# A change to a kernel

A Trainium2 kernel in Tile for eight cores. Each change is traced through the code before it is run; then its result is given, and at the end why.

## The inputs

From the reference program:

~~~python
D_MODEL = 1024
BATCH = 1
SEQ = 1024
DEPTH = 1
HEAD_DIM = 64
RET_HEADS = 8
DSA_HEADS = 8
RET_WIDTH = RET_HEADS * HEAD_DIM
DSA_WIDTH = DSA_HEADS * HEAD_DIM
MIX_WIDTH = RET_WIDTH + DSA_WIDTH
IDX_HEADS = 8
IDX_DIM = 64
TOPK_MAX = 256
RET_CHUNK = 128
Q_BLOCK = 128
D_FF = 2816
CONV_WIDTH = 3
ROPE_THETA = 10000.0
EPS = 1e-6
IN_SIZES = (RET_WIDTH, RET_WIDTH, RET_WIDTH, RET_WIDTH,
            DSA_WIDTH, HEAD_DIM, HEAD_DIM,
            IDX_HEADS * IDX_DIM, IDX_DIM, IDX_HEADS)
IN_WIDTH = 4 * RET_WIDTH + DSA_WIDTH + 2 * HEAD_DIM + IDX_HEADS * IDX_DIM + IDX_DIM + IDX_HEADS
kernel_name = "hymba_retention_dsa_convglu_sandwich"
_drawn_inputs = setup_float32
def setup_float32(seed: int = 0) -> dict:
    key = jax.random.key(0)
    ks = jax.random.split(key, 11)
    f32 = jnp.float32
    nrm = lambda k, shape, scale: jax.random.normal(k, shape, f32) * scale
    gain = lambda k: 1.0 + 0.02 * jax.random.normal(k, (DEPTH, D_MODEL), f32)
    return {
        "x": jax.random.normal(ks[0], (BATCH, SEQ, D_MODEL), f32),
        "mix_norm_pre": gain(ks[1]),
        "mix_norm_post": gain(ks[2]),
        "w_in": nrm(ks[3], (DEPTH, D_MODEL, IN_WIDTH), D_MODEL ** -0.5),
        "w_out": nrm(ks[4], (DEPTH, MIX_WIDTH, D_MODEL), MIX_WIDTH ** -0.5),
        "ffn_norm_pre": gain(ks[5]),
        "ffn_norm_post": gain(ks[6]),
        "w_up": nrm(ks[7], (DEPTH, D_MODEL, 2 * D_FF), D_MODEL ** -0.5),
        "conv_w": nrm(ks[8], (DEPTH, CONV_WIDTH, 2 * D_FF), CONV_WIDTH ** -0.5),
        "conv_b": nrm(ks[9], (DEPTH, 2 * D_FF), 0.01),
        "w_down": nrm(ks[10], (DEPTH, D_FF, D_MODEL), D_FF ** -0.5),
    }
def setup_float32(seed=0):
    import zlib
    import numpy as np
    out = dict(_drawn_inputs(seed))
    spreads = {}
    factors = {'mix_norm_post': 3.387, 'ffn_norm_pre': 3.242, 'ffn_norm_post': 4.76, 'conv_b': 6.842}
    for name, (base, spread) in spreads.items():
        noise = np.random.default_rng([zlib.crc32(name.encode()), seed]).standard_normal(out[name].shape)
        drawn = base * np.exp(spread * noise) if base else spread * noise
        out[name] = __import__('jax').numpy.asarray(drawn.astype(out[name].dtype))
    for name, factor in factors.items():
        out[name] = (out[name] * factor).astype(out[name].dtype)
    return out
def setup_inputs():
    return {k: jnp.asarray(v).astype(jnp.bfloat16) for k, v in setup_float32(0).items()}
~~~

## The kernel

This version passes the check below. Parts that the changes do not touch are left out, as marked.

~~~python
import contextlib
import numpy as np
import ml_dtypes
import concourse.bass as bass
from concourse import mybir
from concourse.replica_groups import PhysicalAddress, get_dma_mask_from_physical, logical_to_physical_core_id
BF = mybir.dt.bfloat16
F16 = mybir.dt.float16
F32 = mybir.dt.float32
ALU = mybir.AluOpType
ACT = mybir.ActivationFunctionType
PSUM = bass.MemoryType.PSUM
GROUP = [list(range(8))]
ROUNDS = 7
HALF = -512.0
NEG = -1e30
HIDDEN = -6e4
C_COS, C_SIN, C_POS, C_BRK, C_CAP, C_EI, C_GS, C_W = 0, 32, 64, 65, 67, 68, 84, 92
C_COC = C_W + 15 * ROUNDS
C_SIC, C_XI, C_KAP, C_UP, C_DN, C_MSK, C_END = C_COC + 32, C_COC + 64, C_COC + 72, C_COC + 80, C_COC + 84, C_COC + 88, C_COC + 95
UNITS = (((7, 0, 512, 0), (7, 512, 512, 512)), ((0, 0, 128, 0), (6, 0, 384, 128), (6, 384, 512, 512)),
         ((1, 0, 256, 0), (5, 0, 256, 256), (5, 256, 512, 512)), ((2, 0, 384, 0), (4, 0, 128, 384), (4, 128, 512, 512)),
         ((3, 0, 512, 0),))
SPANS = (((7, 0, 1024),), ((0, 0, 128), (6, 128, 896)), ((1, 0, 256), (5, 256, 768)), ((2, 0, 384), (4, 384, 640)), ((3, 0, 512),))
SLOT = {7: 0, 0: 1, 6: 2, 1: 3, 5: 4, 2: 5, 4: 6, 3: 7}
def input_shard_spec():
    return {"x": (None, ("core_a", "core_b", "hbm"), None)}
# ... lines 28 to 64 left out
def root_of(arm):
    first = arm.logical - arm.logical % 8
    phys = logical_to_physical_core_id(first, arm.node_id_4)
    return PhysicalAddress.from_phys(phys, node_id=arm.node_id_4)
def eight(src, dst):
    mask, n = get_dma_mask_from_physical(src, dst), 0
    for b in range(16):
        if mask >> b & 1:
            n += 1
            if n > 8:
                mask &= ~(1 << b)
    return mask
def kernel(tc, ins, outs):
    nc = tc.nc
    out = outs[0]
    PE, V, A, G, S = nc.tensor, nc.vector, nc.scalar, nc.gpsimd, nc.sync
# ... lines 81 to 83 left out
    def after(inst, earlier, cls=mybir.DependencyClass.Sync):
        tc.add_manual_dep(inst.ins, earlier.ins.name,
                          mybir.DependencyInfo(cls, mybir.DependencyReason.DATA), reason="bulk loads in turn")
    bulk_q = []
    def bulk(o, i, behind=None):
        d = S.dma_start(out=o, in_=i)
        if len(bulk_q) >= 3:
            after(d, bulk_q[-3])
        if behind is not None:
            after(d, behind)
        bulk_q.append(d)
        return d
    ORD = {mybir.EngineType.PE, mybir.EngineType.Activation, mybir.EngineType.DVE, mybir.EngineType.SP, mybir.EngineType.Pool}
    with contextlib.ExitStack() as es:
        cst = es.enter_context(tc.tile_pool(name="cst", bufs=1))
        wk = es.enter_context(tc.tile_pool(name="wk", bufs=1))
        at_cm = tc.tile_pool(name="at", bufs=1)
        at = at_cm.__enter__()
        ps_cm = tc.tile_pool(name="ps", bufs=1, space=PSUM)
# ... lines 103 to 105 left out
        def big():
            return ps.tile([128, 1024], F32, name="big", tag="big", bufs=2)
        def sm(dt=F32):
            return ps.tile([128, 512] if dt == F32 else [128, 1024], dt, name="sm", tag="sm", bufs=4)
        A.preload_act_table_set("natural_log_exp_and_others")
        xc = at.tile([128, 1024], BF, name="xc")
        S.dma_start(out=xc[:], in_=ins["x"][0])
        w_in = ins["w_in"][0].rearrange("(k p) c -> p k c", p=128)
        wi = wk.tile([128, 8, 3272], BF, name="wi", tag="wbig")
        bulk(wi[:, :, 3200:3272], w_in[:, :, 3200:3272])
        xb = wk.tile([128, 1024], BF, name="xb")
# ... lines 117 to 124 left out
        gb = cst.tile([128, 3, 1024], BF, name="gb")
        g8 = cst.tile([8, 128], BF, name="g8")
        A.dma_start(out=g8[:], in_=ins["mix_norm_pre"][0].rearrange("(k p) -> k p", p=128))
        idh = cst.tile([128, 128], F16, name="idh")
        A.dma_start(out=idh[:], in_=idh_d[:, :])
        tab = cst.tile([128, C_END], F32, name="tab")
        S.dma_start(out=tab[:], in_=tab_d[bass.ds(pid * 128, 128), :])
        pida = A.partition_id()
        for c0 in (2688, 2944):
            bulk(wi[:, :, c0:c0 + 256], w_in[:, :, c0:c0 + 256])
        eps6 = cst.tile([128, 3], F32, name="eps6")
# ... lines 136 to 138 left out
        fz = at.tile([128, 512], BF, name="fz")
        V.memset(fz[:], 0.0)
        iqT = at.tile([128, 8, 8, 16], F16, name="iqT", tag="iqs0")
        wg = at.tile([128, 1152], F16, name="wg", tag="wg")
        ev1 = at.tile([128, 8, 128], F16, name="ev1")
        V.memset(iqT[64:128], 0.0)
        V.memset(ev1[64:128], 0.0)
        V.memset(wg[:], 0.0)
        def warm(n, lhs, rhs):
            f = sm()
            for _ in range(n):
                PE.matmul(f[:], lhs, rhs, start=True, stop=True)
        def rstd(ss, n, k, name):
            t = wk.tile([128, k], F32, name=name + "a")
            A.activation(t[:], ss, ACT.Ln, scale=1.0 / n, bias=eps6[:, 0:1])
            r = wk.tile([128, k], F32, name=name + "r")
            last = A.activation(r[:], t[:], ACT.Exp, scale=-0.5)
            return r, last
        def root(r, a, b):
            A.activation(r, a, ACT.Ln, bias=b)
            return A.activation(r, r, ACT.Exp, scale=-0.5)
        def t4(src, k0):
            p = sm(F16)
            for k in range(4):
                PE.transpose(p[:, k * 128:(k + 1) * 128], src[:, (k0 + k) * 128:(k0 + k + 1) * 128], idh[:])
            return p[:, 0:512].rearrange("p (k r) -> p k r", k=4)
        warm(7, fz[:, 0:128], fz[:])
        junk = at.tile([128, 1024], BF, name="junk", tag="pr", bufs=2)
        ss0 = at.tile([128, 2], F32, name="ss0")
        r0 = wk.tile([128, 2], F32, name="r0")
        gT = at.tile([128, 8], F32, name="gT")
# ... lines 170 to 174 left out
        xs = at.tile([128, 1024], F16, name="xs", tag="t2b", bufs=2)
        hTc = at.tile([128, 8, 128], F16, name="hTc")
        for c in range(2):
            V.tensor_scalar(xs[:, c * 512:(c + 1) * 512], xc[:, c * 512:(c + 1) * 512], r0[:, 0:1], None, ALU.mult)
        def turn_c(c):
            V.tensor_tensor(hTc[:, 4 * c:4 * c + 4, :], pc_[c], gT[:, 4 * c:4 * c + 4].unsqueeze(2).to_broadcast([128, 4, 128]), ALU.mult)
# ... lines 181 to 184 left out
        iot = at.tile([128, 1024], F32, name="iot", tag="t4", bufs=3)
        G.iota(iot[:], [[1, 1024]], base=0, channel_multiplier=0, allow_small_or_imprecise_dtypes=True)
        iotp = at.tile([128, 128], F32, name="iotp")
        G.iota(iotp[:], [[1, 128]], base=0, channel_multiplier=-1, allow_small_or_imprecise_dtypes=True)
        maskb = at.tile([128, 1024], BF, name="maskb", tag="mb")
        c01 = cst.tile([128, 128], F16, name="c01")
        xs2 = at.tile([128, 1024], F16, name="xs2", tag="t2b", bufs=2)
        hTs = at.tile([128, 8, 128], F16, name="hTs")
# ... lines 193 to 195 left out
        warm(2, fz[:, 0:128], fz[:])
        def proj(dst, c0, n, h=None):
            h = hTs if h is None else h
            for k in range(8):
                PE.matmul(dst, h[:, k, :], wi[:, k, c0:c0 + n], start=(k == 0), stop=(k == 7))
        tabs = (tab[:, C_COS:C_COS + 32], tab[:, C_SIN:C_SIN + 32])
        tabc = (tab[:, C_COC:C_COC + 32], tab[:, C_SIC:C_SIC + 32])
        def rope_mul(E, src, H, name, tag, bufs, cs, between=lambda: None):
            t1 = at.tile([128, H, 2, 32], F32, name=name + "t1", tag=tag, bufs=bufs)
            t2 = at.tile([128, H, 2, 32], F32, name=name + "t2", tag=tag, bufs=bufs)
            for t, tb in ((t1, cs[0]), (t2, cs[1])):
                tb = tb.unsqueeze(1).unsqueeze(1) if len(tb.shape) == 2 else tb.unsqueeze(2)
                E.tensor_tensor(t[:], src, tb.to_broadcast([128, H, 2, 32]), ALU.mult)
                if t is t1:
                    between()
            return t1[:], t2[:]
        def rope_add(E, dst, t12, between=lambda: None):
            t1, t2 = t12
            E.tensor_tensor(dst[:, :, 0:32], t1[:, :, 0], t2[:, :, 1], ALU.subtract)
            between()
            E.tensor_tensor(dst[:, :, 32:64], t1[:, :, 1], t2[:, :, 0], ALU.add)
        def halves(p):
            return p.rearrange("p (h t d) -> p h t d", t=2, d=32)
        def heads(p):
            return p[:, 0:512].rearrange("p (h d) -> p h d", h=8)
# ... lines 221 to 225 left out
        ks2 = at.tile([128, 2, 64], F16, name="ks2")
        V.tensor_tensor(hTs[:, 4:8, :], ph[1], gT[:, 4:8].unsqueeze(2).to_broadcast([128, 4, 128]), ALU.mult)
        rope_add(V, ks2[:, 0:1], rope_mul(V, halves(pk[:, 0:64]), 1, "kr", "t2k", 3, tabc))
        pay = at.tile([128, 192], F16, name="pay")
        pay1 = at.tile([64, 128], F16, name="pay1")
        pq = [sm()]
        proj(pq[0][:, 0:256], 2688, 256)
        pkt = sm(F16)
        PE.transpose(pkt[0:64, 0:128], ks2[:, 0], idh[:])
        payw = A.copy(pay1[:], pkt[0:64, 0:128])
        ev = at.tile([128, 8, 192], F16, name="ev")
        with tc.collective(replica_groups=GROUP, shared_outs=[ev1[0:64]], sems=1) as cc:
            (recv,) = cc.sems
            inc = cc.remote_dma_broadcast_einops(ev1[0:64], pay1[:], remote_sem=recv, repeat="R p f -> S p R f")
            cc.wait_inc(recv, inc, acquire=[ev1[0:64]])
        rtab = []
        for w, col in ((0, C_XI), (1, C_KAP)):
            cs = []
            for a in range(2):
                t = at.tile([128, 8, 32], F32, name=f"rtab{w}{a}")
                G.tensor_tensor(t[:], tabc[a].unsqueeze(1).to_broadcast([128, 8, 32]),
                                tab[:, col:col + 8].unsqueeze(2).to_broadcast([128, 8, 32]), ALU.mult)
                cs.append(t[:])
            rtab.append(cs)
        rep = at.tile([128, 8, 8, 16], BF, name="rep")
        G.tensor_copy(rep[:], idh[:].rearrange("p (g i) -> p g i", g=8).unsqueeze(2).to_broadcast([128, 8, 8, 16]))
        bulk(wi[:, :, 2560:2688], w_in[:, :, 2560:2688], behind=payw)
        for i, c0 in enumerate((512, 768, 2048, 2304, 1024, 1280, 0, 256, 1536, 1792)):
            bulk(wi[:, :, c0:c0 + 256], w_in[:, :, c0:c0 + 256])
        wo = cst.tile([128, 8, 1024], BF, name="wo")
        w_out = ins["w_out"][0].rearrange("(k p) c -> p k c", p=128)
        for k in range(0, 8, 2):
            bulk(wo[:, k:k + 2], w_out[:, k:k + 2])
        for i, nm in ((1, "mix_norm_post"), (2, "ffn_norm_pre"), (3, "ffn_norm_post")):
            S.dma_start(out=gb[:, i - 1], in_=ins[nm][0:1, :].to_broadcast([128, 1024]))
        idb = cst.tile([128, 128], BF, name="idb")
        S.dma_start(out=idb[:], in_=idb_d[:, :])
        cA = cst.tile([88, 128], BF, name="cA")
        S.dma_start(out=cA[0:44, :], in_=ins["conv_b"][0].rearrange("(t p) -> t p", p=128))
        S.dma_start(out=cA[44:88, :], in_=ins["conv_w"][0, 2].rearrange("(t p) -> t p", p=128))
        cB = cst.tile([88, 128], BF, name="cB")
        S.dma_start(out=cB[:], in_=ins["conv_w"][0, 0:2].rearrange("j (t p) -> (j t) p", p=128))
        w_up = ins["w_up"][0].rearrange("(k p) c -> p k c", p=128)
        w_dn = ins["w_down"][0].rearrange("(k p) c -> p k c", p=128)
        NCH = 11
        wus = [None] * NCH
        def load_up(ci, pool, behind=None):
            tgu = pool.tile([128, 2, 8, 256], BF, name=f"wu{ci}", tag=f"wu{ci}")
            for gu in range(2):
                c0 = 2816 * gu + ci * 256
                bulk(tgu[:, gu], w_up[:, :, c0:c0 + 256], behind=behind)
            wus[ci] = tgu
        NRES = 4
        for ci in range(NRES - 2):
            load_up(ci, cst)
        CC = at.tile([128, ROUNDS, 5], F32, name="CC")
        G.memset(CC[:], 1.0)
        prev = at.tile([128, 4, 128], F16, name="prev")
        G.memset(prev[:], 0.0)
        dgm = at.tile([128, 7, 128], F16, name="dgm")
        G.tensor_tensor(dgm[:], idh[:].unsqueeze(1).to_broadcast([128, 7, 128]),
                        tab[:, C_MSK:C_MSK + 7].unsqueeze(2).to_broadcast([128, 7, 128]), ALU.mult)
        aqT = at.tile([128, 8, 8, 16], F16, name="aqT")
        G.memset(aqT[0:64], 0.0)
        def pe_t2(src, j0):
            p = sm(F16)
            for j in range(2):
                PE.transpose(p[:, j * 128:(j + 1) * 128], src[:, 2 * (j0 + j):2 * (j0 + j) + 2].rearrange("p a b -> p (a b)"), idh[:])
            return p[:, 0:256].rearrange("p (j r) -> p j r", j=2)
        def pe_t4(src):
            p = sm(F16)
            for j in range(4):
                PE.transpose(p[:, j * 128:(j + 1) * 128], src[:, 2 * j:2 * j + 2].rearrange("p a b -> p (a b)"), idh[:])
            return p[:, 0:512].rearrange("p (j r) -> p j r", j=4)
        piw = sm()
        proj(piw[:, 0:8], 3264, 8)
        pq.append(sm())
        proj(pq[1][:, 0:256], 2944, 256)
        iws = at.tile([128, 8], F32, name="iws")
        wmx = at.tile([128, 1], F32, name="wmx")
        def weights_max():
            V.tensor_reduce(wmx[:], iws[:], mybir.AxisListType.X, ALU.max, apply_absolute_value=True)
        def weights_scale():
            V.tensor_scalar(wmx[:], wmx[:], 128.0, 1e-20, ALU.mult, ALU.add)
            V.tensor_copy(gs[:], tab[:, C_GS:C_GS + 8])
            V.reciprocal(wmx[:], wmx[:])
        ei = tab[:, C_EI:C_EI + 16].unsqueeze(1).to_broadcast([128, 8, 16])
        gs = at.tile([128, 8], F16, name="gs")
        lw = at.tile([128, 8, 16], F16, name="lw", tag="t2k", bufs=3)
        iqs = at.tile([128, 8, 64], F16, name="iqs", tag="iqr")
        def half_mul(c, between=lambda: None):
            return rope_mul(V, halves(pq[c][:, 0:256]), 4, f"qr{c}", "t1k", 4, tabs, between)
        def half_add(c, t12):
            rope_add(V, iqs[:, 4 * c:4 * c + 4], t12, weights_max if c == 0 else lambda: None)
        def half_turn(c):
            p = sm(F16)
            for h in range(4):
                PE.transpose(p[0:64, h * 128:(h + 1) * 128], iqs[:, 4 * c + h], idh[:])
            (A.copy if c == 0 else V.tensor_copy)(iqT[0:64].rearrange("p g h i -> p h g i")[:, 4 * c:4 * c + 4],
                                                  p[0:64, 0:512].rearrange("p (h g i) -> p h g i", h=4, g=8))
        rqs = at.tile([128, 16, 64], F16, name="rqs")
        rv = at.tile([128, 8, 64], F16, name="rv")
        rg = at.tile([128, 512], F32, name="rg", tag="t2b", bufs=2)
        eg = at.tile([128, 512], F32, name="eg")
        spay = at.tile([128, 4, 64], BF, name="spay")
        sev = at.tile([128, 8, 4, 64], BF, name="sev")
        rT = at.tile([128, 2, 4, 128], F16, name="rT")
        sc0 = at.tile([128, 8, 128], F16, name="sc0", tag="iqs0")
        rosr = at.tile([128, 8, 64], F16, name="rosr")
        of = at.tile([128, 8, 64], F32, name="of", tag="t2b", bufs=2)
        st = {}
        def project(c0, h=hTc):
            p = sm()
            proj(p[:], c0, 512, h)
            return p
        def side(w, p):
            rf = at.tile([128, 512], F32, name="rf", tag="rf", bufs=2)
            A.copy(rf[:], p[:])
            rope_add(G, rqs[:, 8 * w:8 * w + 8], rope_mul(G, halves(rf[:]), 8, f"rr{w}", "t2k", 3, rtab[w]))
        def step_ak():
            p = sm()
            proj(p[:, 0:128], 2560, 128, hTc)
            rf = at.tile([128, 64], F32, name="rfk")
            A.copy(rf[:], p[:, 0:64])
            A.copy(pay[:, 128:192], p[:, 64:128])
            rope_add(G, ks2[:, 1:2], rope_mul(G, halves(rf[:]), 1, "akr", "t2k", 3, tabc))
        def step_akT(p):
            A.copy(pay[:, 0:128], p[:, 0:128])
            with tc.collective(replica_groups=GROUP, shared_outs=[ev[:]], sems=1) as cc:
                (recv,) = cc.sems
                inc = cc.remote_dma_broadcast_einops(ev[:], pay[:], remote_sem=recv, repeat="R p f -> S p R f")
                cc.wait_inc(recv, inc, acquire=[ev[:]])
        def step_k():
            pkk = project(512)
            side(1, pkk)
        def step_v():
            A.copy(rv[:], heads(project(1024)))
        def step_q():
            side(0, project(0))
        def step_aq():
            p = project(2048, hTs)
            rf = at.tile([128, 512], F32, name="rf", tag="rf", bufs=2)
            A.copy(rf[:], p[:])
            rope_add(G, aqs, rope_mul(G, halves(rf[:]), 8, "ar", "t2k", 3, tabs))
        def step_aqT(c):
            p = sm(F16)
            for h in range(4):
                PE.transpose(p[64:128, h * 128:(h + 1) * 128], aqs[:, 4 * c + h], idh[:])
            A.copy(aqT[64:128].rearrange("p g h i -> p h g i")[:, 4 * c:4 * c + 4],
                   p[64:128, 0:512].rearrange("p (h g i) -> p h g i", h=4, g=8))
        def step_logits():
            st["lp"] = [logits(0), logits(1)]
        def step_g():
            st["pg"] = project(1536)
        def step_gcopy():
            p = st["pg"]
            A.activation(rg[:], p[:], ACT.Relu, bias=eps6[:, 2:3])
            A.activation(eg[:], rg[:], ACT.Exp, scale=-1.0, bias=eps6[:, 2:3])
            A.activation(eg[:], eg[:], ACT.Ln, bias=1.0)
            A.activation(eg[:], eg[:], ACT.Exp, scale=-1.0)
            A.activation(rg[:], rg[:], ACT.Identity, bias=eps6[:, 1:2])
            G.tensor_tensor(eg[:], eg[:], rg[:], ALU.mult)
        def step_state():
            pst = sm()
            for j in range(4):
                PE.matmul(pst[:, j * 128:(j + 1) * 128], rqs[:, 8 + 2 * j:10 + 2 * j].rearrange("p a b -> p (a b)"),
                          rv[:, 2 * j:2 * j + 2].rearrange("p a b -> p (a b)"), start=True, stop=True)
            pst3 = pst[:, 0:512].rearrange("p (j d) -> p j d", j=4)
            for half in range(2):
                q = slice(64 * half, 64 * half + 64)
                V.tensor_tensor(spay[q], pst3[q, :, q], tab[q, C_UP:C_UP + 4].unsqueeze(2).to_broadcast([64, 4, 64]), ALU.mult)
            with tc.collective(replica_groups=GROUP, shared_outs=[sev[:]], sems=1) as cc:
                (recv,) = cc.sems
                inc = cc.remote_dma_broadcast_einops(sev[:].rearrange("p r j d -> p r (j d)"), spay[:].rearrange("p j d -> p (j d)"),
                                                     remote_sem=recv, repeat="R p f -> S p R f")
                cc.wait_inc(recv, inc, acquire=[sev[:]])
        def step_kT():
            A.copy(rT[:, 1], pe_t4(rqs[:, 8:16]))
        def step_qT():
            A.copy(rT[:, 0], pe_t4(rqs[:, 0:8]))
        def step_scores(half):
            scr = sm()
            lo = 64 * half
            for j in range(4):
                PE.matmul(scr[:, j * 128:(j + 1) * 128], rT[lo:lo + 64, 1, j, :], rT[lo:lo + 64, 0, j, :], start=True, stop=True)
            hs = slice(4 * half, 4 * half + 4)
            A.copy(sc0[:, hs], scr[:].rearrange("p (h c) -> p h c", h=4))
            G.tensor_tensor(sc0[:, hs], sc0[:, hs], c01[:].unsqueeze(1).to_broadcast([128, 4, 128]), ALU.mult)
        def step_prev():
            pp = sm()
            for m in range(7):
                PE.matmul(pp[:, 0:256], dgm[:, m], sev[:, m].rearrange("p j d -> p (j d)"), start=(m == 0), stop=(m == 6))
            pp3 = pp[:, 0:256].rearrange("p (j d) -> p j d", j=4)
            for half in range(2):
                q = slice(64 * half, 64 * half + 64)
                V.tensor_tensor(prev[q, :, q], pp3[q], tab[q, C_DN:C_DN + 4].unsqueeze(2).to_broadcast([64, 4, 64]), ALU.mult)
        def step_out():
            po = sm()
            for j in range(4):
                PE.matmul(po[:, j * 128:(j + 1) * 128], rT[:, 0, j, :], prev[:, j, :], start=True, stop=False)
                for half in range(2):
                    h = 2 * j + half
                    PE.matmul(po[:, h * 64:(h + 1) * 64], sc0[:, half * 4 + j, :], rv[:, h, :], start=False, stop=(half == 1))
            A.copy(of[:], heads(po))
            o2 = at.tile([128, 8, 64], F32, name="o2", tag="t2k", bufs=3)
            A.activation(o2[:], heads(po), ACT.Square)
            st["o2"] = o2
            G.tensor_tensor(of[:], of[:], eg[:].rearrange("p (h d) -> p h d", h=8), ALU.mult)
        def step_norm():
            oss = at.tile([128, 8], F32, name="oss")
            V.tensor_reduce(oss[:], st["o2"][:], mybir.AxisListType.X, ALU.add)
            rr, _ = rstd(oss[:], 64, 8, "rr_")
            ros = at.tile([128, 8, 64], F16, name="ros", tag="iqr")
            G.tensor_tensor(ros[:], of[:], rr[:].unsqueeze(2).to_broadcast([128, 8, 64]), ALU.mult)
            with tc.collective(replica_groups=GROUP, shared_outs=[rosr[:]], sems=1) as cc:
                (recv,) = cc.sems
                inc = cc.remote_dma_broadcast_einops(rosr[:].rearrange("p h d -> p (h d)").rearrange_multi_partition("(r i) f -> r i f", r=8),
                                                     ros[:].rearrange("p h d -> p (h d)").rearrange_multi_partition("(s i) f -> s i f", s=8),
                                                     remote_sem=recv, rearrange="R S i f -> S R i f")
                st["sent"] = cc.last_trigger
                cc.wait_inc(recv, inc, acquire=[rosr[:]])
        t12 = half_mul(0)
        V.tensor_copy(iws[:], piw[:, 0:8])
        half_add(0, t12)
        weights_scale()
        half_turn(0)
        t12 = half_mul(1, lambda: V.tensor_scalar(iws[:], iws[:], wmx[:], None, ALU.mult))
        V.tensor_tensor(lw[:], ei, iws[:].unsqueeze(2).to_broadcast([128, 8, 16]), ALU.mult)
        half_add(1, t12)
        warm(1, fz[:, 0:128], fz[:])
        pw = sm()
        PE.matmul(pw[:, 0:8], lw[:].rearrange("p h i -> p (h i)"), gs[:], start=True, stop=True)
        warm(2, fz[:, 0:128], fz[:])
        half_turn(1)
        warm(2, fz[:, 0:128], fz[:])
        V.tensor_tensor(wg[:, 0:1152].rearrange("p (g s) -> p g s", s=144)[:, :, 0:16], ei,
                        pw[:, 0:8].unsqueeze(2).to_broadcast([128, 8, 16]), ALU.mult)
        def masks():
            V.tensor_scalar(maskb[:], iot[:], tab[:, C_POS:C_POS + 1], HIDDEN, ALU.is_gt, ALU.mult)
            V.tensor_scalar(c01[:], iotp[:], 0.0, None, ALU.is_ge)
        scp = [big()[:, 0:512], big()[:, 0:512]]
        half_units = [tuple(sg for sg in u if (sg[3] < 512) == (half == 0)) for u in UNITS for half in range(2)]
        half_units = [u for u in half_units if u]
        pieces = []
        for n, u in enumerate(half_units):
            for g, c0, k, off in u:
                cuts = [c0] + [512] * (c0 < 512 < c0 + k) + [c0 + k]
                pieces += [(n, g, a, b - a, off % 512 + a - c0) for a, b in zip(cuts, cuts[1:])]
        last_of = {a // 512: (n, g) for n, g, a, k, off in pieces}
        rls = {}
        def blocks(c0, n):
            return ev[:, c0 // 128:(c0 + n) // 128, 0:128]
        def blocks1(c0, n):
            return ev1[:, c0 // 128:(c0 + n) // 128, :]
        def score(u):
            sp = sm()
            for g, c0, n, off in half_units[u]:
                PE.matmul(sp[:, off % 512:off % 512 + n], iqT[:, g].rearrange("p h i -> p (h i)"), blocks1(c0, n), start=True, stop=True)
            w = sum(sg[2] for sg in half_units[u])
            ra = at.tile([128, 512], F16, name="rl", tag="rl", bufs=6)
            if u % 2 == 0:
                A.activation(ra[:, 0:w], sp[:, 0:w], ACT.Relu, scale=0.125)
            else:
                V.tensor_scalar(ra[:, 0:w], sp[:, 0:w], 0.0, 0.125, ALU.max, ALU.mult)
            rls[u] = ra
        def weigh(u):
            for n, g, c0, k, off in pieces:
                if n == u:
                    b, o = c0 // 512, c0 % 512
                    PE.matmul(scp[b][:, o:o + k], wg[:, g * 128:(g + 1) * 128], rls[u][:, off:off + k],
                              start=(g == 7), stop=(last_of[b] == (u, g)))
# ... lines 497 to 508 left out
        isc = at.tile([128, 1024], F16, name="isc")
        ssq = at.tile([128, 3], F32, name="ssq")
# ... lines 511 to 517 left out
        sq2 = at.tile([128, 2], F32, name="sq2")
        A.activation(sq2[:], tab[:, C_BRK:C_BRK + 2], ACT.Ln, scale=ssq[:, 2:3])
        A.activation(sq2[:], sq2[:], ACT.Exp, scale=0.5)
        aqs = at.tile([128, 8, 64], F16, name="aqs")
        w0 = at.tile([128, 1], F32, name="w0")
        V.tensor_tensor(w0[:], sq2[:, 0:1], sq2[:, 1:2], ALU.add)
        W = at.tile([128, 3, ROUNDS + 1, 5], F32, name="W")
# ... lines 525 to 527 left out
        junk3 = at.tile([128, 1024], BF, name="junk3", tag="wg")
        junk2 = at.tile([128, 1024], BF, name="junk2", tag="pr", bufs=2)
        o3 = at.tile([128, 3, 5], F32, name="o3")
        mn = at.tile([128, 8], F32, name="mn")
        den = at.tile([128, 8], F32, name="den")
        rden = at.tile([128, 8], F32, name="rden")
        ats = at.tile([128, 8, 64], F16, name="ats", tag="wg")
        selb = at.tile([128, 1024], BF, name="selb", tag="mb")
        def logits(u):
            lp = big()
            for g, c0, n, off in UNITS[u]:
                PE.matmul(lp[:, off:off + n], aqT[:, g].rearrange("p h i -> p (h i)"), blocks(c0, n), start=(off % 512 == 0), stop=False)
            return lp
        lms, prs, pTs = {}, {}, {}
        def masked(u, lp):
            for g, c0, n, off in UNITS[u]:
                PE.matmul(lp[:, off:off + n], rep[:, g].rearrange("p h i -> p (h i)"), selb[:, c0:c0 + n], start=False, stop=((off + n) % 512 == 0))
            lm = at.tile([128, 1024], F32, name="lm", tag="t4", bufs=3)
            for g, off, w in SPANS[u]:
                V.tensor_scalar(lm[:, off:off + w], lp[:, off:off + w], -0.125, 3e38, ALU.mult, ALU.min, accum_out=mn[:, SLOT[g]:SLOT[g] + 1])
            lms[u] = lm
        def expo(u):
            pr = at.tile([128, 1024], F16, name="pr", tag="pr", bufs=2)
            for g, off, w in SPANS[u]:
                A.activation(pr[:, off:off + w], lms[u][:, off:off + w], ACT.Exp, bias=mn[:, SLOT[g]:SLOT[g] + 1], scale=-1.0, accum_out=den[:, SLOT[g]:SLOT[g] + 1])
            prs[u] = pr
        def turn(u):
            n = sum(w for _, _, w in SPANS[u])
            pt = sm(F16)
            for b in range(0, n, 128):
                PE.transpose(pt[:, b:b + 128], prs[u][:, b:b + 128], idh[:])
            pT = at.tile([128, 1024], F16, name="pT", tag="pT", bufs=2)
            V.tensor_copy(pT[:, 0:n], pt[:, 0:n])
            pTs[u] = pT
        def values(u):
            if u == 0:
                st["pav"] = sm()
            for g, off, w in SPANS[u]:
                for b in range(w // 128):
                    PE.matmul(st["pav"][:, SLOT[g] * 64:(SLOT[g] + 1) * 64], pTs[u][:, off + b * 128:off + (b + 1) * 128], ev[:, b, 128:192],
                              start=(b == 0), stop=(b == w // 128 - 1))
        def scale_out(u):
            a = SLOT[SPANS[u][0][0]]
            b = a + len(SPANS[u])
            V.reciprocal(rden[:, a:b], den[:, a:b])
            V.tensor_tensor(ats[:, a:b], st["pav"][:, a * 64:b * 64].rearrange("p (n d) -> p n d", d=64),
                            rden[:, a:b].unsqueeze(2).to_broadcast([128, b - a, 64]), ALU.mult)
        def att_t(u):
            p = sm(F16)
            gs_ = [g for g, _, _ in SPANS[u]]
            for n, g in enumerate(gs_):
                for par in range(2):
                    PE.transpose(p[64 * par:64 * par + 64, n * 128:(n + 1) * 128], ats[:, SLOT[g]], idh[:])
            a4 = attT[:].rearrange("p j (g i) -> p j g i", i=16)
            step = gs_[-1] - gs_[0] if len(gs_) > 1 else 1
            for par in range(2):
                q = slice(64 * par, 64 * par + 64)
                A.copy(a4[q, :, gs_[0]:gs_[-1] + 1:step],
                       p[q, 0:128 * len(gs_)].rearrange("p (g j t i) -> p t j g i", t=2, i=16, j=4)[:, par])
        step_k()
        gaps = [(step_aq,), (step_v,), (step_state, step_kT), (step_q,), (lambda: step_aqT(0),), (lambda: step_aqT(1), step_g, lambda: warm(1, idh[:], hTc[:, 0:4])),
                (step_logits, step_gcopy, step_qT)]
        def count(r, s):
            V.tensor_scalar((junk3 if s else junk)[:], isc[:], W[:, s, r, 4:5], -768.0, ALU.is_ge, ALU.add, accum_out=CC[:, r, s:s + 1])
        def weights():
            V.tensor_scalar(W[:, :, 0:ROUNDS, 0:4], tab[:, C_W:C_W + 15 * ROUNDS].rearrange("p (s r c) -> p s r c", s=3, c=5)[:, :, :, 0:4],
                            w0[:], None, ALU.mult)
        for r in range(ROUNDS):
            quad = r + 1 < ROUNDS
            count(r, 0)
            if quad:
                A.activation(junk2[:], isc[:], ACT.Sign, bias=W[:, 1, r, 4:5], accum_out=CC[:, r, 1:2])
                count(r, 2)
            if r == 0:
                weights()
            for step in gaps[r]:
                step()
            for s in ((1, 0, 2) if r + 2 < ROUNDS else (0,)):
                V.scalar_tensor_tensor(o3[:, s], CC[:, r], HALF, W[:, s, r], ALU.is_ge, ALU.mult, accum_out=W[:, s, r + 1, 4:5])
        thr = at.tile([128, 1], F32, name="thr")
        V.tensor_scalar(thr[:], W[:, 0, ROUNDS, 4:5], tab[:, C_CAP:C_CAP + 1], None, ALU.min)
        V.tensor_scalar(selb[:], isc[:], thr[:], NEG, ALU.is_lt, ALU.mult)
        retT = wk.tile([128, 4, 128], F16, name="retT")
        attT = wk.tile([128, 4, 128], F16, name="attT")
        def step_retT():
            A.copy(retT[:], pe_t4(rosr))
        def outp(ks):
            for k in ks:
                lh = retT[:, k, :] if k < 4 else attT[:, k - 4, :]
                for c in range(2):
                    PE.matmul(pm[c], lh, wo[:, k, c * 512:(c + 1) * 512], start=(k == 0), stop=(k == 7))
        masked(0, st["lp"][0])
        masked(1, st["lp"][1])
        expo(0)
        step_scores(0)
        step_scores(1)
        expo(1)
        steps = {0: (step_prev,), 1: (), 2: (step_norm,), 3: (lambda: warm(3, idh[:], hTc[:, 0:4]),), 4: (lambda: warm(3, idh[:], hTc[:, 0:4]),)}
        for u in range(5):
            if u + 2 < 5:
                masked(u + 2, logits(u + 2))
            turn(u)
            if u == 1:
                step_out()
            if u + 2 < 5:
                expo(u + 2)
            for step in steps[u]:
                step()
            if u:
                values(u - 1)
                scale_out(u - 1)
            if u >= 2:
                att_t(u - 2)
        pm = [big(), big()]
        pm = [p[:, 0:512] for p in pm]
        values(4)
        scale_out(4)
        step_retT()
        att_t(3)
        outp((0, 1))
        att_t(4)
        outp((2, 3))
        for c in range(2):
            for k in range(4, 8):
                PE.matmul(pm[c], attT[:, k - 4, :], wo[:, k, c * 512:(c + 1) * 512], start=False, stop=(k == 7))
        at_cm.__exit__(None, None, None)
        ff = es.enter_context(tc.tile_pool(name="ff", bufs=1, reuse_waits="tile"))
        wd = wk.tile([128, 22, 1024], BF, name="wd", tag="wbig")
        def load_dn(j0):
            bulk(wd[:, j0:j0 + 2], w_dn[:, j0:j0 + 2])
        load_up(NRES - 2, cst, behind=st["sent"])
        for j0 in range(0, 6, 2):
            load_dn(j0)
        load_up(NRES - 1, ff)
        HALVES = (slice(0, 512), slice(512, 1024))
        junkf = ff.tile([128, 1024], BF, name="junkf")
        def row_sum(name, srcs):
            ss = ff.tile([128, 4], F32, name=name)
            for c in range(2):
                A.activation(junkf[:, HALVES[c]], srcs[c], ACT.Square, scale=1.0 / 32, accum_out=ss[:, c:c + 1])
            V.tensor_scalar(ss[:, 2:3], ss[:, 0:1], 1e-6, None, ALU.add)
            root(ss[:, 3:4], ss[:, 1:2], ss[:, 2:3])
            return ss[:, 3:4]
        r1 = row_sum("ss1", pm)
        warm(3, idb[:], wo[:, 0, 0:512])
        warm(4, idb[:], junkf[:, HALVES[0]])
        warm(4, idb[:], junkf[:, HALVES[1]])
        t1 = ff.tile([128, 1024], F32, name="t1", tag="f4", bufs=2)
        V.tensor_tensor(t1[:, HALVES[0]], pm[0], gb[:, 0, HALVES[0]], ALU.mult)
        V.tensor_tensor(t1[:, HALVES[1]], pm[1], gb[:, 0, HALVES[1]], ALU.mult)
        h1 = ff.tile([128, 1024], F32, name="h1")
        hg = ff.tile([128, 1024], F32, name="hg", tag="f4", bufs=2)
        for c in range(2):
            V.scalar_tensor_tensor(h1[:, HALVES[c]], t1[:, HALVES[c]], r1, xb[:, HALVES[c]], ALU.mult, ALU.add)
        r2 = row_sum("ss2", [h1[:, q] for q in HALVES])
        warm(3, idb[:], junkf[:, HALVES[0]])
        warm(2, idb[:], junkf[:, HALVES[1]])
        V.tensor_tensor(hg[:, HALVES[0]], h1[:, HALVES[0]], gb[:, 1, HALVES[0]], ALU.mult)
        V.tensor_tensor(hg[:, HALVES[1]], h1[:, HALVES[1]], gb[:, 1, HALVES[1]], ALU.mult)
        pc = sm(BF)
        PE.transpose(pc[:, 0:88], cA[:], idb[0:88, 0:88])
        PE.transpose(pc[:, 128:216], cB[:], idb[0:88, 0:88])
        cv = cst.tile([128, 4, 44], F32, name="cv")
        A.copy(cv[:, 0:2], pc[:, 0:88].rearrange("p (a t) -> p a t", a=2))
        A.copy(cv[:, 2:4], pc[:, 128:216].rearrange("p (a t) -> p a t", a=2))
        hs = ff.tile([128, 1024], F16, name="hs")
        h2T = ff.tile([128, 8, 8, 18], F16, name="h2T")
        hp = ff.tile([128, 144], F16, name="hp")
        V.memset(hp[:], 0.0)
        for c in range(2):
            V.tensor_scalar(hs[:, HALVES[c]], hg[:, HALVES[c]], r2, None, ALU.mult)
        for c in range(2):
            p = t4(hs, 4 * c)
            p = p.rearrange("p k (g i) -> p k g i", g=8)
            A.copy(hp[:, bass.ds((pida + 1) // 8 * 16, 128)].rearrange("p (g k r) -> p k g r", g=8, k=8)[:, 4 * c:4 * c + 4], p[:, :, :, 14:16])
            V.tensor_copy(h2T[:, 4 * c:4 * c + 4, :, 2:18], p)
        A.preload_act_table_set("silu_and_others")
        hev = ff.tile([128, 8, 128], F16, name="hev")
        with tc.collective(replica_groups=GROUP, shared_outs=[hev[:]], sems=1) as cc:
            (recv,) = cc.sems
            inc = cc.remote_dma_broadcast_einops(hev[:], hp[:, 0:128], remote_sem=recv, repeat="R p f -> S p R f")
            hpw = cc.last_trigger
            cc.wait_inc(recv, inc, acquire=[hev[:]])
        for ci in range(NRES, NCH):
            load_up(ci, ff, behind=hpw if ci == NRES else None)
            if ci >= NRES + 2:
                load_dn(2 * ci - 6)
        load_dn(16)
        load_dn(18)
        load_dn(20)
        ps_cm.__exit__(None, None, None)
        pf_pool = es.enter_context(tc.tile_pool(name="pf", bufs=1, space=PSUM, reuse_waits="tile"))
        pf = [pf_pool.tile([128, 512], F32, name=f"pf{c}") for c in range(2)]
        pu0 = [pf_pool.tile([128, 512], F32, name="pu", tag="pu", bufs=6) for _ in range(2)]
        def first_up(j, cols):
            for gu in range(2):
                for k in range(8):
                    PE.matmul(pu0[j][:, gu * 144:gu * 144 + 144].rearrange("p (g i) -> p g i", g=8)[:, :, cols],
                              wus[0][:, gu, k, j * 128:j * 128 + 128], h2T[:, k, :, cols], start=(k == 0), stop=(k == 7))
        first_up(0, slice(2, 18))
        first_up(1, slice(2, 18))
        V.tensor_copy(h2T[:, :, :, 0:2], hev[:, bass.ds((pidv + 7) % 8, 1)].rearrange("p o (g k r) -> p (o k) g r", g=8, k=8))
        first_up(0, slice(0, 2))
        first_up(1, slice(0, 2))
        order_cm.__exit__(None, None, None)
        pend = []
        LAG = 6
        def down(j, hh, c):
            PE.matmul(pf[c][:], hh[:], wd[:, j, HALVES[c]], start=(j == 0), stop=(j == 21))
        for j in range(22):
            w = wus[j // 2]
            jj = j % 2
            if j < 2:
                pus = [pu0[j]]
            else:
                pus = [pf_pool.tile([128, 512], F32, name="pu", tag="pu", bufs=6) for _ in range(1 if j < 21 else 2)]
            pus = [pus[0], pus[-1]]
            res = []
            for gu in range(2):
                dst = pus[gu][:, gu * 144:gu * 144 + 144]
                if j < 2:
                    continue
                for k in range(8):
                    PE.matmul(dst, w[:, gu, k, jj * 128:(jj + 1) * 128], h2T[:, k].rearrange("p g i -> p (g i)"), start=(k == 0), stop=(k == 7))
            for gu in range(2):
                dst = pus[gu][:, gu * 144:gu * 144 + 144]
                t = j + 22 * gu
                d3 = dst.rearrange("p (g i) -> p g i", g=8)
                y = ff.tile([128, 128], F32, name=f"y{gu}", tag=f"y{gu}", bufs=6)
                y3 = y[:].rearrange("p (g i) -> p g i", g=8)
                A.activation(y3, d3[:, :, 2:18], ACT.Identity, scale=cv[:, 1, t:t + 1], bias=cv[:, 0, t:t + 1])
                V.scalar_tensor_tensor(y3, d3[:, :, 1:17], cv[:, 3, t:t + 1], y3, ALU.mult, ALU.add)
                V.scalar_tensor_tensor(y3, d3[:, :, 0:16], cv[:, 2, t:t + 1], y3, ALU.mult, ALU.add)
                res.append(y)
            sg = ff.tile([128, 128], F32, name="sg", tag="sg", bufs=4)
            silu = A.activation(sg[:], res[0][:], ACT.Silu)
            hh = ff.tile([128, 128], BF, name="hh", tag="hh", bufs=9)
# ... lines 765 to 773 left out
        for c in range(2):
            down(*pend[-1], c)
        with tc.issue_after(silu.ins):
            A.preload_act_table_set("natural_log_exp_and_others")
        r3 = row_sum("ss3", [p[:] for p in pf])
        t3 = ff.tile([128, 1024], F32, name="t3", tag="f4", bufs=2)
        V.tensor_tensor(t3[:, HALVES[0]], pf[0][:], gb[:, 2, HALVES[0]], ALU.mult)
        PIECES = ((0, 0, 2), (0, 2, 2), (0, 4, 4), (1, 0, 8), (2, 0, 8), (3, 0, 8))
        N4 = 256
        obs, oevs = [], []
        for i, (b, g0, ng) in enumerate(PIECES):
            oev = ff.tile([128, ng, N4], BF, name=f"oev{i}", tag=f"wu{NRES + i}")
            G.memset(oev[:], 0.0)
            oevs.append(oev)
        for b in range(4):
            ob = ff.tile([128, N4], BF, name=f"ob{b}")
            if b == 2:
                V.tensor_tensor(t3[:, HALVES[1]], pf[1][:], gb[:, 2, HALVES[1]], ALU.mult)
            V.scalar_tensor_tensor(ob[:], t3[:, b * N4:(b + 1) * N4], r3, h1[:, b * N4:(b + 1) * N4], ALU.mult, ALU.add)
            obs.append(ob)
        with tc.collective(replica_groups=GROUP, shared_outs=[o[:] for o in oevs], sems=len(PIECES)) as cc:
            for arm in tc.SwitchCoreId([mybir.EngineType.Pool]):
                rank = arm.logical % 8
                if rank > 0:
                    pa = root_of(arm)
                    for i, (b, g0, ng) in enumerate(PIECES):
                        cc.remote_dma_fused([bass.RemoteDMATransfer(
                            dma_engine_mask=eight(arm.pa.phys, pa.phys),
                            pieces=[([bass.Src(obs[b][16 * (g0 + g):16 * (g0 + g) + 16])],
                                     [bass.Dst(oevs[i][16 * rank:16 * rank + 16, g], rid=pa.rid, pnc=pa.pnc, write_sem=cc.sems[i].sem)])
                                    for g in range(ng)])])
                else:
                    cc.wait_entry_barrier(synchronizes=[o[:] for o in oevs])
                    for i in range(len(PIECES)):
                        cc.wait_inc(cc.sems[i], 56, acquire=[oevs[i][:]])
        def own(b):
            A.dma_start(out=out[0].rearrange("(g p) f -> p g f", p=128)[0:16, :, b * N4:(b + 1) * N4].rearrange("i g f -> g i f"), in_=obs[b][:])
        def others(E, i):
            b, g0, ng = PIECES[i]
            E.dma_start(out=out[0].rearrange("(g p) f -> p g f", p=128)[16:128, g0:g0 + ng, b * N4:(b + 1) * N4], in_=oevs[i][16:128])
        own(0)
        own(1)
# ... lines 816 to 824 left out
~~~

## The check

Each version is built for the chip and then run in the instruction-level simulator with its race detector on. The run must end, and the outputs must be finite and agree with the reference within bounds. A version can fail by a data race, a semaphore race, a deadlock, NaN or inf, wrong values, a read of memory that it has not written, or a refusal by the build. The simulator fills memory that was never written with NaN and refuses most reads of bytes that still belong to an earlier tile. Tile gives a tile its slot at its first write; tiles of one tag take their slots in the order in which the code first writes them, while other ready work may be reordered; a deadlock over slots is found when the kernel is built. The race detector takes semaphore waits and drains, with what follows from them, as order. Queue order serves between TensorE's matmuls and transposes, except in the row-tile case below; on another engine it does not order a compute instruction's write after an earlier compute instruction's read, whatever the distance. It also counts as data races, when nothing orders them, two engines on one PSUM bank and 32-partition quadrant, reads included; two matmuls from different row tiles of one tiling mode into one bank and quadrant; and two Pool instructions in which different Q7 cores both read or both write the same 16 partitions, the cores being counted from each operand's start partition. A wait on an engine's compute instruction covers its earlier compute instructions. Most reads of SBUF or PSUM bytes last written under another tensor's name are refused, padding included.

## Change 1, to the kernel above

~~~diff
--- before.py
+++ after.py
@@ -269,15 +269,16 @@
         w_dn = ins["w_down"][0].rearrange("(k p) c -> p k c", p=128)
         NCH = 11
         wus = [None] * NCH
-        def load_up(ci, pool, behind=None):
-            tgu = pool.tile([128, 2, 8, 256], BF, name=f"wu{ci}", tag=f"wu{ci}")
-            for gu in range(2):
+        def load_up(ci, pool, behind=None, part=(0, 1)):
+            if wus[ci] is None:
+                wus[ci] = pool.tile([128, 2, 8, 256], BF, name=f"wu{ci}", tag=f"wu{ci}")
+            for gu in part:
                 c0 = 2816 * gu + ci * 256
-                bulk(tgu[:, gu], w_up[:, :, c0:c0 + 256], behind=behind)
-            wus[ci] = tgu
+                bulk(wus[ci][:, gu], w_up[:, :, c0:c0 + 256], behind=behind)
         NRES = 4
         for ci in range(NRES - 2):
             load_up(ci, cst)
+        load_up(NRES - 2, cst, part=(0,))
         CC = at.tile([128, ROUNDS, 5], F32, name="CC")
         G.memset(CC[:], 1.0)
         prev = at.tile([128, 4, 128], F16, name="prev")
@@ -383,8 +384,7 @@
             A.activation(eg[:], rg[:], ACT.Exp, scale=-1.0, bias=eps6[:, 2:3])
             A.activation(eg[:], eg[:], ACT.Ln, bias=1.0)
             A.activation(eg[:], eg[:], ACT.Exp, scale=-1.0)
-            A.activation(rg[:], rg[:], ACT.Identity, bias=eps6[:, 1:2])
-            G.tensor_tensor(eg[:], eg[:], rg[:], ALU.mult)
+            G.tensor_scalar(rg[:], rg[:], -69.0, None, ALU.add)
         def step_state():
             pst = sm()
             for j in range(4):
@@ -419,30 +419,33 @@
             for half in range(2):
                 q = slice(64 * half, 64 * half + 64)
                 V.tensor_tensor(prev[q, :, q], pp3[q], tab[q, C_DN:C_DN + 4].unsqueeze(2).to_broadcast([64, 4, 64]), ALU.mult)
-        def step_out():
-            po = sm()
+        def step_out_mm():
+            po = st["po"] = sm()
             for j in range(4):
                 PE.matmul(po[:, j * 128:(j + 1) * 128], rT[:, 0, j, :], prev[:, j, :], start=True, stop=False)
                 for half in range(2):
                     h = 2 * j + half
                     PE.matmul(po[:, h * 64:(h + 1) * 64], sc0[:, half * 4 + j, :], rv[:, h, :], start=False, stop=(half == 1))
+        def step_out():
+            po = st["po"]
             A.copy(of[:], heads(po))
             o2 = at.tile([128, 8, 64], F32, name="o2", tag="t2k", bufs=3)
             A.activation(o2[:], heads(po), ACT.Square)
             st["o2"] = o2
             G.tensor_tensor(of[:], of[:], eg[:].rearrange("p (h d) -> p h d", h=8), ALU.mult)
+        def step_sum():
+            st["oss"] = at.tile([128, 8], F32, name="oss")
+            V.tensor_reduce(st["oss"][:], st["o2"][:], mybir.AxisListType.X, ALU.add)
         def step_norm():
-            oss = at.tile([128, 8], F32, name="oss")
-            V.tensor_reduce(oss[:], st["o2"][:], mybir.AxisListType.X, ALU.add)
+            oss = st["oss"]
             rr, _ = rstd(oss[:], 64, 8, "rr_")
             ros = at.tile([128, 8, 64], F16, name="ros", tag="iqr")
-            G.tensor_tensor(ros[:], of[:], rr[:].unsqueeze(2).to_broadcast([128, 8, 64]), ALU.mult)
+            st["sent"] = G.tensor_tensor(ros[:], of[:], rr[:].unsqueeze(2).to_broadcast([128, 8, 64]), ALU.mult)
             with tc.collective(replica_groups=GROUP, shared_outs=[rosr[:]], sems=1) as cc:
                 (recv,) = cc.sems
                 inc = cc.remote_dma_broadcast_einops(rosr[:].rearrange("p h d -> p (h d)").rearrange_multi_partition("(r i) f -> r i f", r=8),
                                                      ros[:].rearrange("p h d -> p (h d)").rearrange_multi_partition("(s i) f -> s i f", s=8),
                                                      remote_sem=recv, rearrange="R S i f -> S R i f")
-                st["sent"] = cc.last_trigger
                 cc.wait_inc(recv, inc, acquire=[rosr[:]])
         t12 = half_mul(0)
         V.tensor_copy(iws[:], piw[:, 0:8])
@@ -618,24 +621,31 @@
                     PE.matmul(pm[c], lh, wo[:, k, c * 512:(c + 1) * 512], start=(k == 0), stop=(k == 7))
         masked(0, st["lp"][0])
         masked(1, st["lp"][1])
-        expo(0)
         step_scores(0)
         step_scores(1)
+        G.tensor_tensor(eg[:], eg[:], rg[:], ALU.mult)
+        step_prev()
+        expo(0)
         expo(1)
-        steps = {0: (step_prev,), 1: (), 2: (step_norm,), 3: (lambda: warm(3, idh[:], hTc[:, 0:4]),), 4: (lambda: warm(3, idh[:], hTc[:, 0:4]),)}
         for u in range(5):
             if u + 2 < 5:
+                if u == 1:
+                    step_out_mm()
+                if u == 2:
+                    step_sum()
                 masked(u + 2, logits(u + 2))
             turn(u)
             if u == 1:
                 step_out()
+            if u == 2:
+                step_norm()
             if u + 2 < 5:
                 expo(u + 2)
-            for step in steps[u]:
-                step()
             if u:
                 values(u - 1)
                 scale_out(u - 1)
+            if u in (2, 3):
+                warm(1, idh[:], hTc[:, 0:4])
             if u >= 2:
                 att_t(u - 2)
         pm = [big(), big()]
@@ -655,7 +665,7 @@
         wd = wk.tile([128, 22, 1024], BF, name="wd", tag="wbig")
         def load_dn(j0):
             bulk(wd[:, j0:j0 + 2], w_dn[:, j0:j0 + 2])
-        load_up(NRES - 2, cst, behind=st["sent"])
+        load_up(NRES - 2, cst, behind=st["sent"], part=(1,))
         for j0 in range(0, 6, 2):
             load_dn(j0)
         load_up(NRES - 1, ff)
@@ -699,14 +709,13 @@
         for c in range(2):
             p = t4(hs, 4 * c)
             p = p.rearrange("p k (g i) -> p k g i", g=8)
-            A.copy(hp[:, bass.ds((pida + 1) // 8 * 16, 128)].rearrange("p (g k r) -> p k g r", g=8, k=8)[:, 4 * c:4 * c + 4], p[:, :, :, 14:16])
+            hpw = A.copy(hp[:, bass.ds((pida + 1) // 8 * 16, 128)].rearrange("p (g k r) -> p k g r", g=8, k=8)[:, 4 * c:4 * c + 4], p[:, :, :, 14:16])
             V.tensor_copy(h2T[:, 4 * c:4 * c + 4, :, 2:18], p)
         A.preload_act_table_set("silu_and_others")
         hev = ff.tile([128, 8, 128], F16, name="hev")
         with tc.collective(replica_groups=GROUP, shared_outs=[hev[:]], sems=1) as cc:
             (recv,) = cc.sems
             inc = cc.remote_dma_broadcast_einops(hev[:], hp[:, 0:128], remote_sem=recv, repeat="R p f -> S p R f")
-            hpw = cc.last_trigger
             cc.wait_inc(recv, inc, acquire=[hev[:]])
         for ci in range(NRES, NCH):
             load_up(ci, ff, behind=hpw if ci == NRES else None)
@@ -783,13 +792,13 @@
         obs, oevs = [], []
         for i, (b, g0, ng) in enumerate(PIECES):
             oev = ff.tile([128, ng, N4], BF, name=f"oev{i}", tag=f"wu{NRES + i}")
-            G.memset(oev[:], 0.0)
             oevs.append(oev)
         for b in range(4):
             ob = ff.tile([128, N4], BF, name=f"ob{b}")
             if b == 2:
-                V.tensor_tensor(t3[:, HALVES[1]], pf[1][:], gb[:, 2, HALVES[1]], ALU.mult)
-            V.scalar_tensor_tensor(ob[:], t3[:, b * N4:(b + 1) * N4], r3, h1[:, b * N4:(b + 1) * N4], ALU.mult, ALU.add)
+                with tc.issue_after(obi.ins):
+                    V.tensor_tensor(t3[:, HALVES[1]], pf[1][:], gb[:, 2, HALVES[1]], ALU.mult)
+            obi = V.scalar_tensor_tensor(ob[:], t3[:, b * N4:(b + 1) * N4], r3, h1[:, b * N4:(b + 1) * N4], ALU.mult, ALU.add)
             obs.append(ob)
         with tc.collective(replica_groups=GROUP, shared_outs=[o[:] for o in oevs], sems=len(PIECES)) as cc:
             for arm in tc.SwitchCoreId([mybir.EngineType.Pool]):
~~~

### Trace

1. Hunks in order.
 - `load_up` gains `part`; half 0 of wu2 (pool `cst`, own tag) is loaded early, half 1 later.
 - `step_gcopy`: the ACT Identity on `rg` becomes `G.tensor_scalar(rg, -69.0, add)`; the eg·rg multiply moves after `step_scores`.
 - `step_out` splits; `po` (tag `sm`, 4 bufs) goes through `st["po"]`. `step_sum` takes the reduce out of `step_norm`. `st["sent"]` becomes the Pool multiply.
 - The attention loop is reordered: `step_prev` before `expo(0)`, fewer `warm` calls.
 - Second wu2 call `part=(1,)`; `hpw` becomes the ACT copy into `hp`.
 - `G.memset(oev[:], 0.0)` goes, for six tiles in tags wu4..wu9 of `ff`.
 - `issue_after(obi.ins)` around one t3 multiply.

2. wu2. First call: `wus[2] is None`, so the tile is made and gu=0 is written, columns 512..767 of `w_up`. Second call: it is not None, gu=1 writes `wus[2][:, 1]`, columns 3328..3583. Both halves are written before the j=4 and j=5 matmuls. For ci=0, 1, 3, 4..10 the default `(0, 1)` behaves as before. `cst` stays open to the end and holds the same tiles, so space does not grow.

3. `rg`. Is -69.0 the same constant as `eps6[:, 1:2]`? The fills of eps6 are left out (lines 136-138). The pattern Relu(x + e2), then Exp(-rg + e2), then adding e1 needs e1 = -e2; the value 69 cannot be read off, but a literal copied from that fill is the natural reading. The new instruction is SBUF to SBUF fp32 on Pool, with an immediate, so PSUM is not involved. ACT's first Exp reads rg before Pool overwrites it, and Tile records that write-after-read. `eg` reaches its final sigmoid by ACT before the moved Pool multiply, which precedes `step_out`'s `of * eg`.

4. Can `of` displace `rg`? Tag `t2b`, bufs 2, is written in the order xs, xs2, rg, of. `of` can take xs2's slot while rg holds xs's. The multiply that ends rg also comes earlier in the code than the first write of `of`. No cycle arises.

5. Reordered loop, PSUM. Before it: scr, scr, pp. u=0: pt0. u=1: po is written in `step_out_mm`, then logits(3) in a `big` slot, pt1, `step_out` reads po, then `pav`. At most po, pt1 and pav are live with one slot spare. u=2: pt2, the warm tile, and att_t's p rotate through three slots beside pav. u=4: pt4 and att_t(2), again short-lived. The `big` tiles: lp0 and lp1 are drained by masked(0), masked(1), and lp2 to lp4 follow as before.

6. Data order in that loop. `step_prev` needs `sev`, whose sends come in `step_state` at r=2, before any core reaches this point, so PE waiting there does not block a peer's send. Its DVE writes of `prev` come before `step_out_mm`. `sc0` is masked by Pool in `step_scores` and read at u=1. `o2` is written by ACT at u=1 and reduced by `step_sum` at u=2, before `step_norm` there; `st["oss"]` is set first. For `lm` (3 bufs), masked(3) at u=1 comes after expo(0), and masked(4) at u=2 after expo(1). `pr` is read by turn(u) before expo(u+2) needs its slot. No engine waits on a later instruction of its own queue.

7. `po` accumulation. Per j the first matmul covers 128 columns with start=True, the next two add to 64 columns each. Inserting nothing between them, the split changes only which instructions follow. The PSUM rule that a first matmul clears the whole bank's bits is met, since each j finishes before the next starts.

8. `behind` handles. `st["sent"]` and `hpw` are now builder returns with `.ins`, which `after` uses. They only pace bulk loads; slot reuse into old `at` bytes carries Tile's own release waits. `hpw` ends as the c=1 copy. `obi` exists by b=2 because b=0 has assigned it.

9. The memset. Who writes `oevs` now? On rank 0: transfers from ranks 1..7 to `oevs[i][16 * rank:16 * rank + 16, g]`, so partitions 16..127 for every g; `wait_inc(..., 56)` equals 7 ranks × 8 units from one transfer's engines. `others` reads `[16:128]`, exactly that range, so rank 0 is covered. Slot ownership: `ev`, `sev`, `rosr` and `hev` are also first claimed by `shared_outs` without memset, so the claim itself works without one.

10. On ranks 1..7: does anything write oev? The arm `if rank > 0` only sends; every `bass.Dst` carries the root's `pa.rid`, `pa.pnc`. The removed memset was the only local write. Does anything there read it? `others(E, i)` issues `in_=oevs[i][16:128]` from an engine E. The core switch is `tc.SwitchCoreId([mybir.EngineType.Pool])` and its loop has ended before `def own`. The printed `own(0)` and `own(1)` stand at function level with no rank test, so every core issues its output DMAs. The calls of `others` are left out (lines 816-824), so whether a rank test guards them is not seen; neither `others` itself nor anything printed carries one.

11. If they run unguarded, rank 1 reads tile oev0, in the slot of wu4, whose bytes were last written by the `w_up` loads under the name wu4. The read covers partitions 16..127, 2·256·2 = 1024 bytes each. Nothing on that core has written them as oev0. Such a read is refused. The memset over the whole tile, on every core, fits that need: rank 0 itself requires no zeros in 16..127, and partitions 0..15 are never read.

12. Weighing. The loop reorder, wu2 split and Pool arithmetic close. The remaining danger is the output DMA on the seven non-root cores, certain on every schedule if the hidden calls follow the unguarded style of `own(0)`. A guard in the hidden lines would make the version pass. The forecast is a refused read of the former wu4..wu9 bytes through `oevs`.

Verdict before the run: it reads memory that it has not written, or goes out of bounds (chance of passing: 40 in 100).

### Result

The version read memory that it had not written, or went out of bounds.

~~~text
concourse.bass_interp.WorkerFailure: Worker process crashed during simulation: 3 (exit code 1), 4 (exit code 1), 6 (exit code 1), 7 (exit code 1), 8 (exit code 1)
Worker 3 raised RuntimeError: Attempt to read data for sbuf tensor oev1_1750 (id: 240) accessed memory that's potentially conflicting with
- wu5_991 (line 274, id: 143)
(The other workers' errors are in this exception's `raised`, and on stderr.)
~~~

## Trying a fix

Step 11 found this fault. Worker 3 names oev1, tile i=1 with tag wu5, and the former bytes of wu5, whose load stands at line 274. The deleted G.memset was the only local write outside the root, so it must return for all six tiles.

~~~diff
--- before.py
+++ after.py
@@ -793,4 +793,5 @@
         for i, (b, g0, ng) in enumerate(PIECES):
             oev = ff.tile([128, ng, N4], BF, name=f"oev{i}", tag=f"wu{NRES + i}")
+            G.memset(oev[:], 0.0)
             oevs.append(oev)
         for b in range(4):
~~~

Each of the six tiles is again written whole under its own name on every core before the collective, as in the passing kernel, so the output reads find oev bytes. Slots and space stay equal, and the collective's entry barrier orders the zeros before the remote writes. The remaining risk is a fault in the reordered attention steps, in the Pool work on rg, or wrong values that the stopped run never compared. That risk looks small. Chance of passing: 88 in 100.

The patched version passed the check.

The pass confirms that local writes of the six tiles stop the refused read; the patched version was not run on a chip. The patch cures it and gives up one part of the change, the memset's removal. "whose load stands at line 274" is false: line 274 makes the tile, and `bulk` loads it at line 277. "must return" is too strong: a rank test round the calls of `others`, which stand in left-out lines, would be another place.

## Why change 1 failed

The deciding rule, that most reads of bytes still belonging to an earlier tile are refused, comes from the stated check and the message. Before the change, `G.memset(oev[:], 0.0)` gave every core a write of each whole tile under its own name, whether or not that core received anything. Without it, a core that only sends has written nothing under the tile's name when the output DMA reads the tile.

On a chip the stale bytes would be old weights. The passing kernel has zeros there on non-root cores, so those rows likely do not count, while the root receives partitions 16 to 127 from its peers. Likely only the checker objects; a chip was not run.

The trace in hindsight. Steps 9 to 11 decided it. One slip: step 1 says "fewer `warm` calls". In the loop there are two calls before and two after; the matmuls fall from 3 + 3 = 6 to 1 + 1 = 2.

Steps 10 and 11 rested on the left-out calls of `others`. The result all but settles that doubt: a refused read of such a tile fits a core other than the root, and the message lists five crashed workers, so at least four of them are not the root. Step 11 worked through `oev0` and `wu4`, the same pattern one tag below the pair in the message.

The value 69 in step 3 rests on a left-out fill. The patched version keeps that line and passed, so the outputs stayed within bounds with it. The loop reorder and the wu2 split passed with it too, though no run tested any of these hunks alone.

To carry over. When an initialising memset of a receive tile is removed, check every core that reads the tile, not just the core that receives: a core that only sends needs its own write before code after the core switch reads the reused slot.
